# A change to a kernel

A Trainium2 kernel in raw Bass. Each change is traced through the code before it is run; then its result is given, and at the end why.

## The inputs

From the reference program:

~~~python
D_MODEL = 1024
BATCH = 1
SEQ = 256
DEPTH = 2
DEC_BATCH = 8
DEC_SEQ = 8
PAST_LEN = 1024
PAGE_SIZE = 128
D_MIX = D_MODEL
D_A = D_MIX // 2
H_A = 4
DV_A = D_A // H_A
DQK_A = DV_A // 2
D_B = D_MIX - D_A
H_B = 4
DK_B = D_B // H_B
DV_B = D_B // H_B
CONV_W = 4
CHUNK = 64
Q_BLOCK = 128
D_FF = 2816
N_EXPERTS = 8
TOP_K = 2
D_FF_E = 2816
ALPHA = (2 * DEPTH) ** 0.25
BETA_INIT = (8 * DEPTH) ** -0.25
LN_EPS = 1e-5
N_DENSE = (DEPTH + 1) // 2
N_MOE = DEPTH // 2
A_Q = 2 * H_A * DQK_A
A_K = 2 * H_A * DQK_A
A_V = H_A * DV_A
B_QKV = 3 * D_B
B_BETA = H_B
B_DECAY = H_B
B_GATE = D_B
D_IN = A_Q + A_K + A_V + B_QKV + B_BETA + B_DECAY + B_GATE
SPLIT_IDX = (A_Q, A_Q + A_K, A_Q + A_K + A_V, A_Q + A_K + A_V + B_QKV,
             A_Q + A_K + A_V + B_QKV + B_BETA, A_Q + A_K + A_V + B_QKV + B_BETA + B_DECAY)
kernel_name = 'hymba_diffattn_gdn_deepnorm_adaln_step'
~~~

The reference program's inputs, by name, type and shape:

~~~text
x_prompt: float32 [1, 256, 1024]
x_sample: float32 [8, 8, 1024]
cache_k: float32 [2, 80, 128, 4, 128]
cache_v: float32 [2, 80, 128, 4, 128]
state_conv: float32 [2, 8, 3, 1536]
state_delta: float32 [2, 8, 4, 128, 128]
page_table: int32 [8, 8]
c_prompt: float32 [1, 1024]
c_sample: float32 [8, 1024]
w_in: float32 [2, 1024, 3592]
w_out: float32 [2, 1024, 1024]
lam_params: float32 [2, 4, 64]
subln_a: float32 [2, 128]
conv_w: float32 [2, 4, 1536]
a_log: float32 [2, 4]
dt_bias: float32 [2, 4]
norm_b: float32 [2, 128]
ada_w: float32 [2, 1024, 6144]
ada_b: float32 [2, 6144]
ln1_g: float32 [2, 1024]
ln1_b: float32 [2, 1024]
ln2_g: float32 [2, 1024]
ln2_b: float32 [2, 1024]
dense_w_up: float32 [1, 1024, 5632]
dense_w_down: float32 [1, 2816, 1024]
moe_router: float32 [1, 1024, 8]
moe_router_b: float32 [1, 8]
moe_w_up: float32 [1, 8, 1024, 5632]
moe_w_down: float32 [1, 8, 2816, 1024]
~~~

## The kernel

This version passes the check below. Parts that the changes do not touch are left out, as marked.

~~~python
from contextlib import ExitStack
import math
import numpy as np
import concourse.bass as bass
from concourse import mybir
ALU = mybir.AluOpType
ACT = mybir.ActivationFunctionType
AX = mybir.AxisListType
F32 = mybir.dt.float32
I32 = mybir.dt.int32
P = 128
D = 1024
KT = D // P
# ... lines 14 to 16 left out
NS = NSEQ * DSEQ
# ... lines 18 to 27 left out
NE = 8
# ... lines 29 to 37 left out
TILES = [(0, 128), (128, 128), (256, 64)]
# ... lines 39 to 55 left out
C_ID, C_TRI, C_TRIS, C_SAME, C_LEV = 0, 128, 256, 320, 384
# ... lines 57 to 74 left out
XN = 512
# ... lines 76 to 80 left out
PARTS = [[(64, 2, 0, 0), (32, 4, 64, 64)], [(64, 2, 128, 0), (32, 4, 96, 64)]]
# ... lines 82 to 102 left out
def constant_tables():
# ... lines 104 to 110 left out
    for n, s in enumerate(LEVELS):
# ... lines 112 to 154 left out
def trunk_kernel(nc, x_p, x_s, cache_k, cache_v, st_conv, st_delta, ptab, c_p, c_s, w_in, w_out, lam_p,
# ... lines 156 to 158 left out
    with ExitStack() as ctx:
# ... lines 160 to 163 left out
        ps = ctx.enter_context(nc.psum_tensor("ps", [P, 8, 512], F32))
# ... lines 165 to 194 left out
        C = sb("C", [P, NC])
        onesm = sb("onesm", [P, P])
# ... lines 197 to 201 left out
        wr = sb("wr", [P, KT + 3, NE])
        small = sb("small", [P, 128])
        route = sb("route", [P, 3, 3, NE + 1])
        cls = sb("cls", [P, NE], I32)
        order = sb("order", [P, NE], I32)
# ... lines 207 to 209 left out
        brb = sb("brb", [P, NE])
# ... lines 211 to 252 left out
        hrow = cut(3 * D).rearrange("p (a n) -> p a n", a=3)
# ... lines 254 to 256 left out
        Sel, SelG = [cut(3 * XN).rearrange("p (a t) -> p a t", a=3) for _ in range(2)]
# ... lines 258 to 260 left out
        yout = hrow
# ... lines 262 to 271 left out
        tri = C[:, C_TRI:C_TRI + P]
# ... lines 273 to 379 left out
        s_hrT = sem("h_rows_psum")
        s_hr = sem("h_rows")
        s_sel = sem("experts_chosen")
        s_pos = sem("slots_counted")
        s_route = sem("routing_ready")
        s_tab2 = sem("late_tables_loaded")
        s_prep = sem("selection_ready")
# ... lines 387 to 401 left out
        s_fa = sem("expert_summed")
# ... lines 403 to 430 left out
        def by_code(eng, i, code):
            c = eng.value_load(cls[0:1, i:i + 1], min_val=0, max_val=8)
            leaves = LAYOUTS[i]
            def chain(k):
                if k == len(leaves) - 1:
                    code(leaves[k])
                    return
                with eng.If(c < k + 1):
                    code(leaves[k])
                with eng.Else():
                    chain(k + 1)
            chain(0)
# ... lines 443 to 445 left out
        def tables(sp):
# ... lines 447 to 458 left out
            for n, v in enumerate((ln1_g, ln1_b, ln2_g, ln2_b)):
# ... lines 460 to 462 left out
        def late_tables(sp):
# ... lines 464 to 474 left out
            ld_late(brb[:], m_rb[0:1, :].to_broadcast([P, NE]))
        N_TABLES, N_LATE = 16 * 15, 16 * 11
        @block.sync
        def _(sp):
# ... lines 479 to 492 left out
            def mlp(w_up, w_dn, pos, e=0):
# ... lines 494 to 497 left out
                for d in range(4):
                    for n, (f0, nf) in enumerate(DN_ROWS):
# ... lines 500 to 505 left out
            for l in range(DEPTH):
# ... lines 507 to 527 left out
                def v_pages(s):
                    numbers = [sp.value_load(pt_sb[0:1, bass.ds(s * NPG + p, 1)], min_val=0, max_val=NPOOL - 1) for p in range(NPG)]
                    for p, pg in enumerate(numbers):
# ... lines 531 to 543 left out
                else:
                    sp.wait_ge(s_route, 1)
                    for i, ranks in enumerate(STAGES):
                        ids = [sp.value_load(order[0:1, r:r + 1], min_val=0, max_val=NE - 1) for r in ranks]
                        ups = [mw_up[0, bass.ds(e, 1)].rearrange("o a b -> (o a) b") for e in ids]
                        dns = [mw_dn[0, bass.ds(e, 1)].rearrange("o a b -> (o a) b") for e in ids]
# ... lines 550 to 588 left out
        def _(pool):
            nc.gpsimd.memset(onesm[:], 1.0).then_inc(s_ones, 1)
# ... lines 591 to 602 left out
            for l in range(DEPTH):
# ... lines 604 to 607 left out
                def pages(s):
                    numbers = [pool.value_load(pt_sb[0:1, bass.ds(s * NPG + p, 1)], min_val=0, max_val=NPOOL - 1) for p in range(NPG)]
                    for p, pg in enumerate(numbers):
# ... lines 611 to 620 left out
                for p, pg in enumerate(numbers):
# ... lines 622 to 639 left out
            nc.gpsimd.memset(mixT[:], 0.0).then_inc(s_fa, KT)
            pool.wait_ge(s_fa, KT)
            pool.wait_ge(s_out, 16 * 8 * DEPTH)
            nc.gpsimd.memset(hrow[64:P, 2, :], 0.0).then_inc(s_hr, 1)
# ... lines 644 to 649 left out
        def _(pe):
# ... lines 651 to 670 left out
            def fill(n, b):
                for _ in range(n):
                    mm(ps[:, b, 0:P], onesm[:], mean1[:], start=True, stop=True)
            def two_tiles(w, b, rhs, n=NTOK, nk=KT, first=True, last=True):
                for o in range(2):
                    for k in range(nk):
                        m = mm(ps[:, b + o, 0:n], w[:, k, o * P:(o + 1) * P], rhs[:, k, 0:n],
                               start=(first and k == 0), stop=(last and k == nk - 1))
                return m
            def narrow(w, b, m=None):
                for k in range(KT):
                    g = 32 * (k % 4)
                    if m is not None:
                        h_block(m, k)
                    i = mm(ps[g:g + 32, b, 0:NTOK], w[:, k:k + 4, :].rearrange("p k n -> p (k n)"), hT[:, k, :],
                           start=(k < 4), stop=(k >= 4))
                i.then_inc(s_nar, 1)
            def narrow_rows(n, b):
                pe.wait_ge(s_narc, n + 1)
                for t, (c0, nt) in enumerate(TILES):
                    m = mm(ps[0:nt, b, 8 * t:8 * t + 8], lnv[:, c0:c0 + nt], C[:, C_GRP:C_GRP + 8], start=True, stop=True)
                return m
            def h_block(m, k):
                pe.wait_ge(s_h, KT * m + k + 1)
                pe.wait_ge(s_hs, 4 * m + k // 2 + 1)
            def first_tiles(w, b, m):
                for k in range(KT):
                    h_block(m, k)
                    for o in range(2):
                        i = mm(ps[:, b + o, 0:NTOK], w[:, k, o * P:(o + 1) * P], hT[:, k, :], start=(k == 0), stop=(k == KT - 1))
                return i
            def up(pos, e, nff, rhs, n):
                for j in range(UP):
                    b = 4 * (j % 2)
                    if j >= 2:
                        pe.wait_ge(s_ff, nff + j - 1)
                    w = take(pos + 2 * j, e)
                    (two_tiles(w, b, rhs, n) if j else first_tiles(w, b, 1)).then_inc(s_chunk, 1)
                    w = take(pos + 2 * j + 1, e)
                    two_tiles(w, b + 2, rhs, n).then_inc(s_chunk, 1)
                pe.wait_ge(s_ff, nff + UP)
            def dense():
                up(POS_MLP[0], 0, 0, hT, NTOK)
                for d in range(4):
                    for i, (f0, nf) in enumerate(DN_ROWS):
                        w = take(POS_MLP[0] + 2 * UP + 3 * d + i)
                        for o in range(2):
                            for k in range(nf):
                                m = mm(ps[:, 2 * d + o, 0:NTOK], w[:, k, o * P:(o + 1) * P], ff[:, f0 + k, :],
                                       start=(i == 0 and k == 0), stop=(i == 2 and k == nf - 1))
                        m.then_inc(s_chunk, 1 + (MLP_POS - MLP_CH if d == 3 and i == 2 else 0))
                    if d:
                        ln_mean(3, (2 * d - 2, 2 * d - 1))
            def take_moe(i, p, nk, W):
                pe.wait_ge(*moe_full(i, p))
# ... lines 726 to 735 stand in the diff
                n = segs[0][1]
                c, part, q = j // 4, j // 2 % 2, j % 2
                W = BGROUPS[c][1]
                if q == 0 and n <= 256:
                    if part == 0:
                        pe.wait_ge(s_bs, 6 * i + c)
                    else:
                        pe.wait_ge(s_bf, 6 * i + c)
                elif q == 0:
                    if part == 0:
                        pe.wait_ge(s_bf, 6 * i + c)
                    else:
                        pe.wait_ge(s_bs, 6 * i + c + 1)
                w = take_moe(i, up_turn(0, j), 4, W)
                for kk in range(4):
                    k = 4 * q + kk
                    if j < 2:
                        pe.wait_ge(s_xe, KT * i + max(k + 1, 2 if n <= 256 else 4))
                    for t in range(W // P):
                        if n <= 256:
                            m = mm(ps[:, 2 * part + t // 2, 256 * (t % 2):256 * (t % 2) + n], w[:, kk, t * P:(t + 1) * P], XEs[i][:, k, 0:n],
                                   start=(k == 0 and t % 2 == 0), stop=(k == KT - 1 and t % 2 == 1))
                        else:
                            for h in range(2):
                                m = mm(ps[:, 2 * h + t // 2, 256 * (t % 2):256 * (t % 2) + n // 2], w[:, kk, t * P:(t + 1) * P],
                                       XEs[i][:, k, n // 2 * h:n // 2 * (h + 1)],
                                       start=(k == 0 and t % 2 == 0), stop=(k == KT - 1 and t % 2 == 1))
                m.then_inc(s_chunk, 1)
            def small_up(segs, j, i):
                g, j = j // 8, j % 24
                c0, M = segs[1 + g // 3]
                G = groups_of(M)
                c, part, q = j // 8, j // 4 % 2, j % 4
                W = GROUPS[c][1]
                if q == 0:
                    pe.wait_ge(s_sf, 6 * i + g)
                w = take_moe(i, up_turn(1, 24 * (g // 3) + j), 2, W)
                for kk in range(2):
                    k = 2 * q + kk
                    if j == 0 and kk == 0:
                        pe.wait_ge(s_xe, KT * (i + 1))
                    x = XEs[i][:, k, c0:c0 + M]
                    if G == 1:
                        for t in range(W // P):
                            m = mm(ps[:, 4 + 2 * part + t // 4, (t % 4) * P:(t % 4) * P + M], w[:, kk, t * P:(t + 1) * P], x,
                                   start=(k == 0 and t % 4 == 0), stop=(k == KT - 1 and (t % 4 == 3 or t == W // P - 1)))
                    else:
                        m = columns_up(4 + part, M, G, c, k, x, w[:, kk, :])
                m.then_inc(s_chunk, 1)
            def columns_up(bank, M, G, c, k, x, w):
                W = GROUPS[c][1]
                if G == 4 and c == 2:
                    for r in range(2):
                        for g in range(4 - 2 * r):
                            m = mm(ps[M * g:M * (g + 1), bank, P * r:P * (r + 1)], x, w[:, 512 * r + P * g:512 * r + P * (g + 1)],
# ... lines 791 to 812 left out
            def down_big(segs, d, i):
# ... lines 814 to 816 left out
                for ff_ in range(nf):
# ... lines 818 to 823 left out
                    for r, (r0, nr) in enumerate(TILES):
# ... lines 825 to 833 left out
            def down_small(segs, d, i):
                e, d = d // 12, d % 12
                M = segs[1 + e][1]
# ... lines 837 to 853 left out
            def turn_rows(segs, i):
# ... lines 855 to 859 left out
                for r, nr in enumerate((P, segs[0][1] - P)):
# ... lines 861 to 908 left out
            def two_experts(segs, i):
                n_act, n_dve = 2 * i, 3 * i
                pack(segs, i)
                for x in range(2):
                    c0, n = segs[x]
                    for j in range(0, 24, 2):
# ... lines 915 to 927 left out
                        if n == 96:
                            for M, G, t0, _ in PARTS[x]:
                                for h in range(2):
# ... lines 931 to 933 left out
                                    for kk in range(2):
                                        k = 2 * (q + h) + kk
                                        m = columns_up(2 * part + (G == 4), M, G, c, k, XEs[i][:, k, t0:t0 + M], w[:, kk, :])
# ... lines 937 to 983 left out
                fill(10, 7)
# ... lines 985 to 995 left out
            fill(24, 7)
            pe.wait_ge(s_tab, N_TABLES)
            pe.wait_ge(s_ones, 10)
            for b, n in enumerate((100, 96, 64, 72)):
                m = tr(ps[:, 0, b * P:b * P + n], vrow[0:n, b, :], ident[0:n, 0:n])
            m.then_inc(s_vecT, 1)
            for k in range(KT):
                if k >= 4:
                    pe.wait_ge(s_lnin, k - 3)
                for t, (c0, nt) in enumerate(TILES):
# ... lines 1006 to 1027 left out
            for l in range(DEPTH):
# ... lines 1029 to 1036 left out
                fill(10, 3)
# ... lines 1038 to 1048 left out
                def value_rows(c, w, t):
                    c0, nt = TILES[t]
# ... lines 1051 to 1057 left out
                def l2_sums(b):
# ... lines 1059 to 1063 left out
                    for o in range(2):
                        m = mm(ps[:, 6 + o, 0:NTOK], onesm[:], ctmp[:, o, :], start=True, stop=True)
# ... lines 1066 to 1077 left out
                for t, (c0, nt) in enumerate(TILES):
# ... lines 1079 to 1105 left out
                for u, (h, qt) in enumerate(units):
# ... lines 1107 to 1220 left out
                fill(12, 7)
                pe.wait_ge(s_bt, l + 1)
                pe.wait_ge(s_l2d, 4 * (l + 1))
                def prepare(T):
                    c0, nt = TILES[T]
                    triT, same = tri, onesm[:]
# ... lines 1227 to 1245 left out
                def levels(tiles):
                    nt, w = P, len(tiles)
                    for v in range(7):
                        for x, T in enumerate(tiles):
                            i0 = 17 * l + w * v + x
                            LM_, X_ = c3(PREP[T][8], nt), c3(PREP[T][9], nt)
                            if v == 0:
                                X_ = ident.rearrange("p (o t) -> p o t", o=1).to_broadcast([P, H, P])
                                if x == 1:
                                    fill(16, 7)
# ... lines 1256 to 1263 left out
                        if 1 <= v <= H:
# ... lines 1265 to 1268 left out
                            mm(ps[:, 4 + g % 2, 0:NTOK], onesm[:], ctmp[:, g % 2, :], start=True, stop=True).then_inc(s_os, 1)
                        for x, T in enumerate(tiles if v else ()):
# ... lines 1271 to 1322 left out
                def prompt_right(T):
                    c0, nt = TILES[T]
# ... lines 1325 to 1329 left out
                def turn_right(T):
                    nt = TILES[T][1]
# ... lines 1332 to 1335 left out
                def new_values(T):
                    nt = TILES[T][1]
# ... lines 1338 to 1355 left out
                def norm_sum(T, b):
                    n = H * TILES[T][1]
                    pe.wait_ge(s_goq, 3 * l + T + 1)
                    mm(ps[:, b, 0:n], onesm[:], sG[:, 0:n], start=True, stop=True).then_inc(s_gos, 1)
                def meanwhile(ks, n):
# ... lines 1361 to 1363 left out
                    if l or not ks:
                        fill(n, 6)
                def all_outputs():
# ... lines 1367 to 1404 left out
                    m.then_inc(s_gR, 1)
                    sample_level(2, 1)
                    turn_right(2)
                    sample_level(2, 2)
                    if l == 0:
                        ada_turn(1, 0, 7)
                    new_values(2)
                    fill(2, 1)
                    n = 3 * l + 2
                    pe.wait_ge(s_gv, n + 1)
                    for h in range(H):
                        m = mm(ps[:, 4, h * P:h * P + NS], c3(vn, P)[0:NS, h, :], c3(QK2, NS)[0:NS, h, :], start=True, stop=True)
                    m.then_inc(s_gO, 1)
                    for h in range(H):
                        if h == 2:
                            if l == 0:
                                pe.wait_ge(*mods(1))
                            norm_sum(2, 7)
                        pe.wait_ge(s_gkm, H * l + h + 1)
                        if h >= 2:
                            pe.wait_ge(s_gSc, 34 * l + 2 + 8 * (h - 1))
                        for s in range(NSEQ):
                            m = mm(ps[:, (5, 2)[h % 2] + s // 4, (s % 4) * P:(s % 4 + 1) * P],
                                   kdm[h % 2][s // 4][:, (s % 4) * P:(s % 4 + 1) * P],
                                   c3(vn, P)[:, h, :], start=True, stop=True)
                        m.then_inc(s_gS, 1)
                prepare(0)
                fill(20, 7)
                pe.wait_ge(s_lm, 17 * l + 1)
                pe.wait_ge(s_gkd, 3 * l + 1)
                prepare(1)
                levels((0, 1))
                pe.wait_ge(s_g2c, 17 * l + 14)
                all_outputs()
                fill(10, 0)
                pe.wait_ge(s_mB, 3 * (l + 1))
                pe.wait_ge(s_mA, H * (l + 1))
                for c in range(4):
                    if c == 1:
                        pe.wait_ge(s_gSc, 34 * l + 34)
                    w = take(POS_WO[l] + c)
                    two_tiles(w, 2 * c, mixT).then_inc(s_chunk, 1)
                    if c:
                        ln_mean(4 * l + 1, (2 * c - 2, 2 * c - 1))
                ln(4 * l + 1, 6)
                ln(4 * l + 2)
                fill(10, 3)
                if l == 0:
                    dense()
                else:
                    narrow(wr, 7, 2 * l + 1)
                    narrow_rows(DEPTH, 6).then_inc(s_rt, 1)
                    def token_rows(t):
                        c0, nt = TILES[t]
                        for k in range(KT):
# ... lines 1460 to 1476 stand in the diff
                    for i in range(N_ST):
                        by_code(pe, i, lambda segs: (three_experts if i < 2 else two_experts)(segs, i))
                ln(4 * l + 3, 6 if l == 0 else 0)
            for k in range(KT):
                pe.wait_ge(s_lnin, KT * 8 + k + 1)
                for t, (c0, nt) in enumerate(TILES):
                    m = tr(ps[0:nt, 2 * t + k // 4, (k % 4) * P:(k % 4 + 1) * P], xT[:, k, c0:c0 + nt], ident)
                if k % 4 == 3:
                    m.then_inc(s_yT, 1)
        @block.scalar
        def _(act):
            A = nc.scalar.activation
            link = Chain(act, s_ca)
            def ln_exp_table():
                nc.scalar.preload_act_table_set("natural_log_exp_and_others")
            def ln_stats(n):
                for p in range(4):
                    act.wait_ge(s_xc, 4 * n + p + 1)
                    A(sq[:, 2 * p:2 * p + 2, :], xc[:, 2 * p:2 * p + 2, :], ACT.Square).then_inc(s_sq, 1)
                act.wait_ge(s_mean, 2 * n + 2)
                link(A(lnv[:], ps[:, 1, 0:NTOK], ACT.Ln, bias=cols[:, 0:1]))
                A(rstd[:, 0, :], lnv[:], ACT.Exp, scale=-0.5).then_inc(s_rstd, 1)
            def ln_mod(n, l, half):
                if n > 0:
                    ln_stats(n)
                act.wait_ge(*mods(l, half))
                for k in range(KT):
                    act.wait_ge(s_xn, 4 * n + k // 2 + 1)
                    A(hT[:, k, 0:SEQ], xc[:, k, 0:SEQ], ACT.Identity, scale=mod[:, l, 24 * half + 8 + k, 0:1],
                      bias=mod[:, l, 24 * half + k, 0:1]).then_inc(s_h, 1)
            def ln_post(n, l, half):
                ln_stats(n)
                for k in range(KT):
                    act.wait_ge(s_xn, 4 * n + k // 2 + 1)
                    c = 32 * half + 8 * l + k
                    A(xT[:, k, :], xc[:, k, :], ACT.Identity, scale=vecT[:, 2, c:c + 1],
                      bias=vecT[:, 2, c + 16:c + 17]).then_inc(s_lnin, 1)
            def rinv(out, psum, scale, bias, last):
                act.wait_ge(*last)
                link(A(lnv[:, 0:psum.shape[-1]], psum, ACT.Ln, scale=scale, bias=cols[:, 1:2]))
                return A(out, lnv[:, 0:psum.shape[-1]], ACT.Exp, scale=-0.5, **({"bias": bias} if bias is not None else {}))
            act.wait_ge(s_vecT, 1)
            act.wait_ge(s_ones, 10)
            cps = ps[:, 0, 3 * P:3 * P + 72]
            A(vecT[:, 0, 0:100], ps[:, 0, 0:100], ACT.Copy).then_inc(s_vec, 1)
            A(vecT[:, 1, 0:96], ps[:, 0, P:P + 96], ACT.Copy).then_inc(s_vec, 1)
            A(vecT[:, 2, 0:64], ps[:, 0, 2 * P:2 * P + 64], ACT.Copy).then_inc(s_vec, 1)
            link(A(siluC[:, :, 0:1], cps[:, 0:8].rearrange("p (k o) -> p k o", o=1), ACT.Silu))
            A(siluC[:, :, 1:9], cps[:, 8:72].rearrange("p (s k) -> p k s", k=8), ACT.Silu).then_inc(s_vec, 1)
            ln_exp_table()
            def mod_rows(l, q, bank):
                act.wait_ge(s_chunk, ada_pos(l, q, KT - 1) + 1)
                if l or q:
                    act.wait_ge(s_adT, 3 * l + q)
                A(mrow, ps[:, bank, :], ACT.Copy).then_inc(s_adE, 1)
            ln_stats(0)
            for l in range(DEPTH):
# ... lines 1534 to 1669 left out
                def decays(T):
                    c0, nt = TILES[T]
# ... lines 1672 to 1679 left out
                def decayed_keys(T):
                    nt = TILES[T][1]
# ... lines 1682 to 1690 left out
                def levels(tiles):
                    for v in range(1, 7):
                        for x, T in enumerate(tiles):
# ... lines 1694 to 1702 left out
                def right_rows(T):
                    nt = TILES[T][1]
# ... lines 1705 to 1710 left out
                def value_rows(T):
                    nt = TILES[T][1]
                    act.wait_ge(s_gV, 3 * l + T + 1)
                    A(vn[0:nt, :], ps[0:nt, 3 if T == 2 else 1, :], ACT.Copy).then_inc(s_gv, 1)
                def out_squares(T):
                    nt = TILES[T][1]
# ... lines 1717 to 1725 left out
                def out_rstd(T):
                    n = H * TILES[T][1]
# ... lines 1728 to 1766 left out
                def pack(segs, i):
                    N = columns(segs)
                    for k in range(KT):
                        act.wait_ge(s_xeT, KT * i + k + 1)
                        A(XEs[i][:, k, 0:N], ps[:, k, 0:N], ACT.Copy).then_inc(s_xe, 1)
# ... lines 1772 to 1796 left out
                def silu_small(segs, g, i):
                    M = segs[1 + g // 3][1]
# ... lines 1799 to 1808 left out
                def turn_small(segs, g, i):
                    M = segs[1 + g // 3][1]
# ... lines 1811 to 1840 left out
                def two_experts(segs, i):
                    pack(segs, i)
                    for x in range(2):
# ... lines 1844 to 1864 left out
                        if n == 96:
                            M, G, t0, _ = PARTS[x][0]
                            for g in range(G):
                                m = A(frow[t0 % P:t0 % P + M, t0 // P, 512 * g:512 * (g + 1)], ps[M * g:M * (g + 1), 4, :], ACT.Copy)
                        elif n == P:
                            m = A(frow[:, x, 0:512], ps[:, 4, :], ACT.Copy)
                        else:
                            r0, nr, b = TALL[x][0]
                            t0 = segs[x][0] + r0
                            m = A(frow[t0 % P:t0 % P + nr, t0 // P, :].rearrange("p (b n) -> p b n", b=2), ps[0:nr, b:b + 2, :], ACT.Copy)
# ... lines 1875 to 1885 left out
                else:
                    act.wait_ge(s_out, 16 * 8 * DEPTH)
                    for t, (c0, nt) in enumerate(TILES):
                        act.wait_ge(s_hrT, t + 1)
                        A(hrow[0:nt, t, :].rearrange("p (a n) -> p a n", a=2), ps[0:nt, 2 * t:2 * t + 2, :], ACT.Copy).then_inc(s_hr, 1)
                    act.wait_ge(s_rtm, 1)
                    A(small[:, 72:96], small[:, 72:96], ACT.Exp).then_inc(s_rte, 1)
                    act.wait_ge(s_route, 2)
                    for i in range(N_ST):
                        by_code(act, i, lambda segs: (three_experts if i < 2 else two_experts)(segs, i))
# ... lines 1896 to 1901 left out
        def _(dve):
# ... lines 1903 to 1965 left out
            for l in range(DEPTH):
# ... lines 1967 to 2014 left out
                def value_copies(c):
                    dve.wait_ge(s_chunk, POS_VO[l] + c + 1)
                    for t, (c0, nt) in enumerate(TILES):
# ... lines 2018 to 2114 left out
                def level_mask(T, v):
                    nt = TILES[T][1]
# ... lines 2117 to 2121 left out
                def decay_sums(T):
                    c0, nt = TILES[T]
# ... lines 2124 to 2138 left out
                def first_masks(T):
                    c0, nt = TILES[T]
                    n = 3 * l + T
                    Gb_, bbs_, QK_, XT_, qd_, kd_, DT_, LT_, LM_, X_, PP_ = PREP[T]
                    mask = (C[0:nt, C_TRIS:C_TRIS + nt] if T == 2 else tri).rearrange("p (o t) -> p o t", o=1).to_broadcast([nt, H, nt])
# ... lines 2144 to 2157 left out
                def level_update(T, v, lev, i0, i1):
                    nt = TILES[T][1]
# ... lines 2160 to 2174 left out
                def levels(tiles):
                    for v in range(7):
                        for x, T in enumerate(tiles):
# ... lines 2178 to 2182 left out
                def right_side(T):
                    c0, nt = TILES[T]
# ... lines 2185 to 2202 left out
                def mix(T):
                    c0, nt = TILES[T]
# ... lines 2205 to 2216 left out
                                                ALU.mult)
                        m.then_inc(s_gkm, 1)
                    dve.wait_ge(s_gR, 3 * l + 3)
                    dve.wait_ge(s_gkd, 3 * l + 3)
                    masked_keys(0)
                    masked_keys(1)
                    dve.wait_ge(s_gO, 3 * l + 3)
                    V.tensor_tensor(c3(oG, nt), c3(ps[:, 4, :], nt), c3(qd2, nt), ALU.add).then_inc(s_goa, 1)
                    if l == 0:
                        mod_add(1, 0, 7)
                    for h in range(H):
                        dve.wait_ge(s_gS, 6 * l + 3 + h)
                        for s in range(NSEQ):
                            V.scalar_tensor_tensor(out=Ss[:, s, h, :], in0=Ss[:, s, h, :], scalar=c3(Gb2, nt)[:, h, 8 * s + 7:8 * s + 8],
                                                   in1=ps[:, (5, 2)[h % 2] + s // 4, (s % 4) * P:(s % 4 + 1) * P], op0=ALU.mult, op1=ALU.add
                                                   ).then_inc(s_gSc, 1)
                        if h + 2 < H:
                            masked_keys(h + 2)
                        if h == 1:
                            mix(2)
                prepare(0)
                prepare(1)
                dve.wait_ge(s_out, 16 * (8 * l + 6))
                levels((0, 1))
                right_side(0)
                decay_sums(2)
                prompt_state(0)
                right_side(1)
                first_masks(2)
                kT = pB[:, 4:8, SEQ:NTOK]
                dve.wait_ge(s_g2c, 17 * l + 14)
                V.memset(kqp[:, :, NSEQ:NSEQ + 1, :], 0.0)
                for h in range(H):
                    V.tensor_copy(kqp[:, h, 0:NSEQ, 0:8], kT[:, h, :].rearrange("p (s t) -> p s t", t=DSEQ))
                    m = V.tensor_copy(kqp[:, h, 0:NSEQ, 8:16], c3(qd2, NS)[:, h, :].rearrange("p (s t) -> p s t", t=DSEQ))
                m.then_inc(s_kq, 1)
                mix(0)
                sample_level(0)
                prompt_state(1)
                sample_level(1)
                mix(1)
                right_side(2)
                sample_level(2)
                sample_states()
                for c in range(4):
                    dve.wait_ge(s_chunk, POS_WO[l] + c + 1)
                    if c == 0:
                        dve.wait_ge(s_xa, 2 * l + 1)
                    residual(ps[:, 2 * c:2 * c + 2, :], 2 * c, l, 0)
                ln(4 * l + 1)
                ln_mod(4 * l + 2, l, 1)
                dve.wait_ge(s_xa, 2 * l + 2)
                def swiglu(pos, e, n0, n, js):
                    for j in js:
                        dve.wait_ge(s_sil, n0 + j + 1)
# ... lines 2272 to 2278 stand in the diff
                    if segs[0][1] == 200:
                        V.memset(table[:, :, 200:224], 0.0)
                    for t in range(3):
# ... lines 2282 to 2293 stand in the diff
                    dve.wait_ge(s_bs, 6 * i + c + 1)
                    dve.wait_ge(*moe_done(i, up_turn(0, 4 * c + 3)))
                    if n <= 256:
                        m = V.tensor_tensor(ff[:, 4 * c:4 * c + nt, 0:n], silB[:, 0:nt, 0:n],
                                            ps[:, 2:2 + nt // 2, :].rearrange("p b (u n) -> p (b u) n", u=2)[:, :, 0:n], ALU.mult)
                    else:
                        for h in range(2):
                            t = slice(n // 2 * h, n // 2 * (h + 1))
                            m = V.tensor_tensor(ff[:, 4 * c:4 * c + nt, t], silB[:, 0:nt, t],
                                                ps[:, 2 * h:2 * h + nt // 2, :].rearrange("p b (u n) -> p (b u) n", u=2)[:, :, 0:n // 2], ALU.mult)
                    m.then_inc(s_bf, 1)
                def ff_columns(dst, gate, bank, G, c):
                    if G == 4 and c == 2:
                        V.tensor_tensor(dst[:, 0:P], gate[:, 0:P], ps[:, bank, 0:P], ALU.mult)
                        return V.tensor_tensor(dst[0:64, P:2 * P], gate[0:64, P:2 * P], ps[0:64, bank, P:2 * P], ALU.mult)
                    n = GROUPS[c][1] // G
                    return V.tensor_tensor(dst[:, 0:n], gate[:, 0:n], ps[:, bank, 0:n], ALU.mult)
                def ff_small(segs, g, i):
                    M = segs[1 + g // 3][1]
                    G, c = groups_of(M), g % 3
                    dve.wait_ge(s_ss, 6 * i + g + 1)
                    dve.wait_ge(*moe_done(i, up_turn(1, 8 * g + 7)))
                    if G == 1:
                        nt = GROUPS[c][1] // P
                        dst = stores[g // 3][:, 8 * c:8 * c + nt, 0:M]
                        m = V.tensor_tensor(dst, dst, ps[:, 6:8, :].rearrange("p b (u n) -> p (b u) n", u=4)[:, 0:nt, 0:M], ALU.mult)
                    else:
                        m = ff_columns(ffr, silS, 5, G, c)
                    m.then_inc(s_sf, 1)
                def small_rows(segs, e, i):
                    c0, M = segs[1 + e]
                    G = groups_of(M)
                    dve.wait_ge(*moe_done(i, down_turn(1, 12 * e + 11)))
                    for b, d, at, n in row_pieces(c0, M):
                        if G == 1:
                            m = V.tensor_copy(frow[d:d + n, b, :].rearrange("p (b n) -> p b n", b=2), ps[at:at + n, 6:8, :])
                        else:
                            w = D // G
                            for g in range(G):
                                m = V.tensor_copy(frow[d:d + n, b, w * g:w * (g + 1)], ps[M * g + at:M * g + at + n, 7, 0:w])
                    return m
                def three_experts(segs, i, ids):
                    select(segs, ids, SelG, 1).then_inc(s_prepg, 1)
                    for c in range(6):
                        ff_big(segs, c, i)
                        ff_small(segs, c, i)
                    small_rows(segs, 0, i).then_inc(s_fb, 1)
                    dve.wait_ge(*moe_done(i, down_turn(0, 11)))
                    if segs[0][1] <= 256:
                        V.tensor_copy(yT[:, 4:8, 0:segs[0][1]], ps[:, 2:4, :].rearrange("p b (u n) -> p (b u) n", u=2)[:, :, 0:segs[0][1]]).then_inc(s_fb, 1)
                        small_rows(segs, 1, i)
                        dve.wait_ge(s_tr, i + 1)
                        V.tensor_copy(frow[0:segs[0][1] - P, 1, :].rearrange("p (b n) -> p b n", b=2), ps[0:segs[0][1] - P, 2:4, :]).then_inc(s_fb, 1)
                    else:
                        for r, (r0, nr) in enumerate(TILES):
# ... lines 2349 to 2351 left out
                def two_experts(segs, i, ids):
                    select(segs, ids, SelG, 1).then_inc(s_prepg, 1)
                    for x in range(2):
# ... lines 2355 to 2370 left out
                        dve.wait_ge(*moe_done(i, SIDE * x + 35))
                        if n == 96:
                            M, G, t0, _ = PARTS[x][1]
                            for g in range(G):
                                m = V.tensor_copy(frow[t0 % P:t0 % P + M, t0 // P, 256 * g:256 * (g + 1)], ps[M * g:M * (g + 1), 5, 0:256])
                        elif n == P:
                            m = V.tensor_copy(frow[:, x, 512:1024], ps[:, 5, :])
                        else:
                            r0, nr, b = TALL[x][1]
                            t0 = segs[x][0] + r0
                            m = V.tensor_copy(frow[t0 % P:t0 % P + nr, t0 // P, :].rearrange("p (b n) -> p b n", b=2), ps[0:nr, b:b + 2, :])
                        m.then_inc(s_fb, 1)
                def stage(i):
                    if i == N_ST - 1:
                        for d in range(4):
                            dve.wait_ge(s_fa, KT * i + 2 * d + 2)
                            residual(mixT[:, 2 * d:2 * d + 2, :], 2 * d, l, 1, False)
                    if i + 1 < N_ST:
                        dve.wait_ge(s_xeT, KT * (i + 1))
                        prepare_stage(i + 1)
                    ids = ranked(i)
                    by_code(dve, i, lambda segs: (three_experts if i < 2 else two_experts)(segs, i, ids))
                    for k in range(KT if i < N_ST - 1 else 0):
                        dve.wait_ge(s_cb, KT * i + k + 1)
                        dve.wait_ge(s_fa, KT * (i + 1))
                        V.tensor_tensor(mixT[:, k, :], mixT[:, k, :], ps[:, k, 0:NTOK], ALU.add).then_inc(s_fa, 1)
                if l == 0:
                    swiglu(POS_MLP[0], 0, 0, NTOK, range(UP))
                    for d in range(4):
                        dve.wait_ge(s_chunk, POS_MLP[0] + 2 * UP + 3 * d + 3)
                        residual(ps[:, 2 * d:2 * d + 2, :], 2 * d, l, 1)
                else:
                    V.memset(route[:], 0.0)
                    V.memset(small[:, 64:96], 0.0)
                    dve.wait_ge(s_nar, DEPTH + 1)
                    V.tensor_copy(lnv[:], ps[:, 7, 0:NTOK]).then_inc(s_narc, 1)
                    dve.wait_ge(s_narc, DEPTH + 1)
                    dve.wait_ge(s_rt, 1)
                    lg = small[:, 72:96].rearrange("p (t e) -> p t e", e=8)
                    V.tensor_tensor(lg[:, 0:2, :], ps[:, 6, 0:16].rearrange("p (t e) -> p t e", e=8),
                                    brb[:].rearrange("p (o e) -> p o e", o=1).to_broadcast([P, 2, 8]), ALU.add)
                    link(V.tensor_tensor(small[0:NS, 88:96], ps[0:NS, 6, 16:24], brb[0:NS, :], ALU.add))
                    sel = route[:, 0, :, 0:NE]
                    pw3 = ctmp[:, 0, 0:192].rearrange("p (t i j) -> p t i j", t=3, i=8)
                    pw4 = ctmp[:, 1, 0:192].rearrange("p (t i j) -> p t i j", t=3, i=8)
                    low = C[:, C_LOW:C_LOW + 64]
                    lj = small[:, 72:96].rearrange("p (t o e) -> p t o e", t=3, o=1).to_broadcast([P, 3, 8, 8])
                    li = small[:, 72:96].rearrange("p (t e o) -> p t e o", t=3, o=1).to_broadcast([P, 3, 8, 8])
                    V.tensor_tensor(pw3, lj, li, ALU.is_equal)
                    link(V.tensor_tensor(pw4, lj, li, ALU.is_gt))
                    link(V.tensor_tensor(pw3, pw3, low.rearrange("p (o i j) -> p o i j", o=1, i=8).to_broadcast([P, 3, 8, 8]), ALU.mult))
                    link(V.tensor_tensor(pw3, pw3, pw4, ALU.add))
                    link(V.tensor_reduce(sel, pw3, AX.X, ALU.add))
                    V.tensor_scalar(sel, sel, 2.0, None, ALU.is_lt).then_inc(s_sel, 1)
                    dve.wait_ge(s_sel, 1)
                    link(V.tensor_reduce(small[:, 64:67], lg, AX.X, ALU.max))
# ... lines 2427 to 2433 stand in the diff
                    worth = ctmp[:, 0, 64:64 + 17 * 8].rearrange("p (i j) -> p i j", j=8)
                    cnt = small[:, 0:8].rearrange("p (o e) -> p o e", o=1).to_broadcast([P, 8, 8])
                    cnt9 = small[:, 0:8].rearrange("p (o e) -> p o e", o=1).to_broadcast([P, 9, 8])
                    own = small[:, 0:8].rearrange("p (e o) -> p e o", o=1).to_broadcast([P, 8, 8])
                    V.tensor_tensor(pw, cnt, own, ALU.is_equal)
                    link(V.tensor_tensor(pw2, cnt, own, ALU.is_gt))
# ... lines 2440 to 2447 stand in the diff
                    link(V.tensor_tensor(pick, rank, place, ALU.is_equal))
                    V.tensor_tensor(worth[:, 0:8, :], pick[:, 0:8, :], number, ALU.mult)
                    link(V.tensor_tensor(worth[:, 8:17, :], pick[:, 8:17, :], cnt9, ALU.mult))
                    link(V.tensor_reduce(small[:, 16:33], worth, AX.X, ALU.add))
                    V.tensor_scalar(order[:], small[:, 16:24], -1.0, None, ALU.add).then_inc(s_route, 1)
                    link(V.tensor_tensor(small[:, 33:42], small[:, 24:33], C[:, C_LIM:C_LIM + 9], ALU.is_gt))
# ... lines 2454 to 2459 stand in the diff
                    prepare_stage(0)
                    dve.wait_ge(s_rte, 1)
                    link(V.tensor_tensor(lg, lg, sel, ALU.mult))
                    link(V.tensor_reduce(small[:, 64:67], lg, AX.X, ALU.add))
                    link(V.reciprocal(small[:, 64:67], small[:, 64:67]))
                    link(V.tensor_tensor(route[:, 1, :, 0:NE], lg, mx, ALU.mult))
                    for i in range(N_ST):
                        stage(i)
                    for d in range(4):
                        dve.wait_ge(s_cb, KT * (N_ST - 1) + 2 * d + 2)
                        residual(ps[:, 2 * d:2 * d + 2, :], 2 * d, l, 1)
                ln(4 * l + 3)
            dve.wait_ge(s_yT, 1)
            for t, (c0, nt) in enumerate(TILES):
                V.tensor_copy(yout[0:nt, t, 0:512], ps[0:nt, 2 * t, :]).then_inc(s_yd, 1)
            dve.wait_ge(s_yT, 2)
            V.tensor_copy(yout[:, 1, 512:], ps[:, 3, :]).then_inc(s_yd, 1)
_INS = ['x_prompt', 'x_sample', 'cache_k', 'cache_v', 'state_conv', 'state_delta', 'page_table', 'c_prompt', 'c_sample',
        'w_in', 'w_out', 'lam_params', 'subln_a', 'conv_w', 'a_log', 'dt_bias', 'norm_b', 'ada_w', 'ada_b',
        'ln1_g', 'ln1_b', 'ln2_g', 'ln2_b', 'dense_w_up', 'dense_w_down', 'moe_router', 'moe_router_b', 'moe_w_up', 'moe_w_down']
_OUTS = [(1, SEQ, D), (NSEQ, DSEQ, D), (DEPTH, 1, SEQ, H, P), (DEPTH, 1, SEQ, H, P), (DEPTH, 1, 3, 1536), (DEPTH, 1, H, P, P),
         (DEPTH, NSEQ, DSEQ, H, P), (DEPTH, NSEQ, DSEQ, H, P), (DEPTH, NSEQ, 3, 1536), (DEPTH, NSEQ, H, P, P)]
def kernel(**inputs):
    import concourse.bacc as _bacc
    from concourse.bass_utils import run_bass_kernel_spmd as _run
    nc = _bacc.Bacc("TRN2", target_bir_lowering=False, num_devices=1)
    arrays, args = {}, []
    host = [(n, np.ascontiguousarray(inputs[n])) for n in _INS]
    host += list(zip(("table_c", "table_dp", "table_ds", "table_dn"), constant_tables()))
    for name, a in host:
        arrays[f"in_{name}_dram"] = a
        args.append(nc.dram_tensor(f"in_{name}_dram", a.shape, mybir.dt.from_np(a.dtype), kind="ExternalInput").ap())
    for i, shape in enumerate(_OUTS):
        args.append(nc.dram_tensor(f"out_{i}_dram", shape, F32, kind="ExternalOutput").ap())
    trunk_kernel(nc, *args)
    r = _run(nc, [arrays], core_ids=[0])
    return tuple(r.results[0][f"out_{i}_dram"] for i in range(len(_OUTS)))
~~~

## The check

Each version is built for the chip and then run in the instruction-level simulator with its race detector on. The run must end, and the outputs must be finite and agree with the reference within bounds. A version can fail by a data race, a semaphore race, a deadlock, NaN or inf, wrong values, a read of memory that it has not written, or a refusal by the build. The simulator fills memory that was never written with NaN and refuses most reads of bytes that still belong to an earlier tile.

## Change 1, to the kernel above

~~~diff
--- before.py
+++ after.py
@@ -726,10 +726,18 @@
                 return moe_slot(i, p, nk, W)
             def pack(segs, i):
                 N = columns(segs)
-                pe.wait_ge(s_prep, i + 1)
+                t0 = 0
+                if i == 0:
+                    pe.wait_ge(s_fa, KT)
+                    for t0 in range(2):
+                        pe.wait_ge(s_prep, t0 + 1)
+                        for k in range(KT):
+                            mm(ps[:, k, 0:N], hrow[:, t0, k * P:(k + 1) * P], Sel[:, t0, 0:N], start=(t0 == 0), stop=False)
+                    t0 = 2
+                pe.wait_ge(s_prep, i + 3)
                 for k in range(KT):
                     pe.wait_ge(s_fa, KT * i + k + 1)
-                    for t in range(3):
+                    for t in range(t0, 3):
                         m = mm(ps[:, k, 0:N], hrow[:, t, k * P:(k + 1) * P], Sel[:, t, 0:N], start=(t == 0), stop=(t == 2))
                     m.then_inc(s_xeT, 1)
             def big_up(segs, j, i):
@@ -1460,17 +1468,20 @@
                             m = tr(ps[0:nt, 2 * t + k // 4, (k % 4) * P:(k % 4 + 1) * P], hT[:, k, c0:c0 + nt], ident)
                         m.then_inc(s_hrT, 1)
                     token_rows(0)
+                    fill(9, 5)
                     pe.wait_ge(s_sel, 1)
+                    for u, (c0, nu) in enumerate(TILES):
+                        m = mm(ps[:, 6, 24:32], onesm[0:nu, :], route[0:nu, 0, u, 0:NE], start=(u == 0), stop=(u == 2))
+                    m.then_inc(s_pos, 1)
                     for t, (c0, nt) in enumerate(TILES):
                         for u in range(t + 1):
                             nu = TILES[u][1]
-                            mm(ps[0:nt, 7, 8 * t:8 * t + 8], onesm[0:nu, 0:nt] if u < t else tri[0:nt, 0:nt], route[0:nu, 0, u, 0:NE],
-                               start=(u == 0), stop=(u == t))
-                    for u, (c0, nu) in enumerate(TILES):
-                        m = mm(ps[:, 7, 24:32], onesm[0:nu, :], route[0:nu, 0, u, 0:NE], start=(u == 0), stop=(u == 2))
+                            m = mm(ps[0:nt, 7, 8 * t:8 * t + 8], onesm[0:nu, 0:nt] if u < t else tri[0:nt, 0:nt], route[0:nu, 0, u, 0:NE],
+                                   start=(u == 0), stop=(u == t))
                     m.then_inc(s_pos, 1)
                     token_rows(1)
                     token_rows(2)
+                    pe.wait_ge(s_route, 1)
                     fill(20, 6)
                     pe.wait_ge(s_hr, 4)
                     pe.wait_ge(s_route, 2)
@@ -2272,7 +2283,7 @@
                         dve.wait_ge(s_chunk, pos + 2 * j + 2 + e * MLP_POS)
                         b = 4 * (j % 2) + 2
                         V.tensor_tensor(ff[:, 2 * j:2 * j + 2, 0:n], sil[:, j % 2, :, 0:n], ps[:, b:b + 2, 0:n], ALU.mult).then_inc(s_ff, 1)
-                def select(segs, ids, table, what):
+                def select(segs, ids, table, what, tiles=False):
                     N = columns(segs)
                     if what and N % P:
                         V.memset(table[:, :, N:P * blocks_of(segs)], 0.0)
@@ -2282,12 +2293,14 @@
                         for (c0, n), e in zip(segs, ids):
                             col = lambda w: route[:, w, t, bass.ds(e, 1)]
                             m = V.tensor_scalar(table[:, t, c0:c0 + n], C[:, C_IOTA:C_IOTA + n], col(2), col(what), ALU.is_equal, ALU.mult)
+                        if tiles and t < 2:
+                            m.then_inc(s_prep, 1)
                     return m
                 def ranked(i):
                     return [dve.value_load(order[0:1, r:r + 1], min_val=0, max_val=NE - 1) for r in STAGES[i]]
                 def prepare_stage(i):
                     ids = ranked(i)
-                    by_code(dve, i, lambda segs: select(segs, ids, Sel, 0).then_inc(s_prep, 1))
+                    by_code(dve, i, lambda segs: select(segs, ids, Sel, 0, i == 0).then_inc(s_prep, 1))
                 def ff_big(segs, c, i):
                     n = segs[0][1]
                     nt = BGROUPS[c][1] // P
@@ -2427,7 +2440,7 @@
                     mx = small[:, 64:67].rearrange("p (t o) -> p t o", o=1).to_broadcast([P, 3, 8])
                     V.tensor_tensor(lg, lg, mx, ALU.subtract).then_inc(s_rtm, 1)
                     dve.wait_ge(s_pos, 1)
-                    link(V.tensor_copy(small[:, 0:8], ps[:, 7, 24:32]))
+                    link(V.tensor_copy(small[:, 0:8], ps[:, 6, 24:32]))
                     pw = ctmp[:, 0, 0:64].rearrange("p (i j) -> p i j", i=8)
                     pw2 = ctmp[:, 1, 0:64].rearrange("p (i j) -> p i j", i=8)
                     pick = ctmp[:, 1, 64:64 + 17 * 8].rearrange("p (i j) -> p i j", j=8)
@@ -2440,8 +2453,6 @@
                     link(V.tensor_tensor(pw, pw, low.rearrange("p (i j) -> p i j", i=8), ALU.mult))
                     link(V.tensor_tensor(pw, pw, pw2, ALU.add))
                     link(V.tensor_reduce(small[:, 8:16], pw, AX.X, ALU.add))
-                    V.tensor_copy(route[:, 2, 0:2, 0:NE], ps[:, 7, 0:16].rearrange("p (t e) -> p t e", e=8))
-                    V.tensor_copy(route[0:NS, 2, 2, 0:NE], ps[0:NS, 7, 16:24])
                     rank = small[:, 8:16].rearrange("p (o e) -> p o e", o=1).to_broadcast([P, 17, 8])
                     place = C[:, C_QV:C_QV + 17].rearrange("p (q o) -> p q o", o=1).to_broadcast([P, 17, 8])
                     number = C[:, C_IOTA:C_IOTA + 8].rearrange("p (o e) -> p o e", o=1).to_broadcast([P, 8, 8])
@@ -2454,6 +2465,9 @@
                     link(V.tensor_tensor(small[:, 33:42], small[:, 33:42], C[:, C_ADD:C_ADD + 9], ALU.mult))
                     link(V.tensor_reduce(small[:, 48:51], small[:, 33:42].rearrange("p (i j) -> p i j", i=N_ST), AX.X, ALU.add))
                     V.tensor_copy(cls[:, 0:N_ST], small[:, 48:51]).then_inc(s_route, 1)
+                    dve.wait_ge(s_pos, 2)
+                    V.tensor_copy(route[:, 2, 0:2, 0:NE], ps[:, 7, 0:16].rearrange("p (t e) -> p t e", e=8))
+                    link(V.tensor_copy(route[0:NS, 2, 2, 0:NE], ps[0:NS, 7, 16:24]))
                     dve.wait_ge(s_out, 16 * 8 * DEPTH)
                     dve.wait_ge(s_fa, KT)
                     dve.wait_ge(s_route, 2)
~~~

### Trace

1. Hunks in order.
- PE `pack`: for `i == 0`, tiles 0 and 1 are multiplied first into banks 0 to 7 under `s_prep` 1 and 2. The wait becomes `i + 3`, and the last loop runs `range(t0, 3)`.
- PE routing: `fill(9, 5)` is added. The counts move from bank 7 to bank 6, columns 24:32, and come first. `s_pos` now rises twice, and `s_route >= 1` precedes `fill(20, 6)`.
- DVE `select`: a `tiles` argument adds an `s_prep` increment after tiles 0 and 1. `prepare_stage` passes `i == 0`.
- DVE routing: counts are read from bank 6. The two copies into `route[:, 2]` move after the `cls` copy, behind `s_pos >= 2`, and the second is linked.

2. Does `s_prep` count correctly? In stage 0, `select` increments at t=0, t=1, and the caller's `.then_inc(s_prep, 1)` acts on the t=2 instruction, giving 3. `t < 2` keeps that last instruction from carrying two increments. Stage 1 adds one (4) and stage 2 one (5). PE waits 1, 2, 3 for i=0, then 4 for i=1 and 5 for i=2. Each `by_code` branch holds the same number of increments. All increments come from DVE, in queue order. No other printed wait names `s_prep`; left-out lines could hold one, but none is visible.

3. Accumulation in `pack`. At i=0, t0=0 each k opens bank k with `start=True`; t0=1 uses `start=False`. After the loop `t0 = 2`, so `range(2, 3)` gives t=2 with `start=(t == 0)` False and stop True. Each of the eight banks holds one open group, because k selects the bank. The PSUM page's warning about two open groups concerns the same bank and quadrant; between the first and last matmul of a bank no other `start=True` reaches it, since no fill or transpose sits inside `pack`. N stays within 512 columns, one bank. At i=1, t0 stays 0 and the three products are as before. The sum order per bank is unchanged, so the values are the same.

4. Are the banks free when the early products start? For i=0 the old per-bank wait was `KT * i + k + 1`, at most 8; `pe.wait_ge(s_fa, KT)` covers all eight. Banks 0 to 5 hold the transposed rows that ACT copies to `hrow`; PE waits `s_hr, 4` first, made of three ACT copies and one pool memset, so both the rows and the banks are ready. Bank 6 was last read by the counts copy. Bank 7 is the new danger: DVE copies `ps[:, 7, 0:16]` and `ps[0:NS, 7, 16:24]`. Both precede `prepare_stage(0)` on DVE, the second is linked, and PE touches bank 7 only after `s_prep >= 1`, attached to a later DVE instruction. That closes it.

5. Does PE read a part of `Sel` being written? At `s_prep` 1, DVE may write `Sel[:, 1]` while PE reads `Sel[:, 0, 0:N]`; these are disjoint columns. Within a tile the increment sits on the last segment's instruction, and the earlier segments precede it on DVE's strict FIFO. The gap memset of columns 200:224 covers `[:, :, ...]`, all tiles, and is issued before the t=0 writes. Rewriting for stage 1 waits `s_xeT` at KT; those eight increments follow each bank's t=2 product, after all stage 0 reads.

6. Bank 6 counts. `narrow_rows` wrote columns 0:24 there. DVE adds the bias from 0:16 and 16:24, the latter linked, then goes on to `s_sel`. PE waits `s_sel` before writing 24:32, so neither a collision nor lost logits arises: the start flag clears bits, not data, and the logits have been read anyway. Three matmuls, u=0,1,2, start at u=0 and stop at u=2, K of 128, 128, 64. DVE waits `s_pos >= 1` on the last of them. While DVE reads bank 6, PE goes on with bank 7 and then banks 2 to 5.

7. Does `fill(20, 6)` collide with that read? PE now waits `s_route >= 1`, raised by the `order` copy, which depends through linked operations on `small[:, 0:8]`. The bank 6 read is complete by then. This wait is needed and present.

8. Bank 7 ranks. Tiles t=0,1,2 run 1, 2, 3 matmuls, each group closed before the next opens, at columns 0, 8, 16. The old contents, the narrow sums, were copied to `lnv` before `s_narc`, which `narrow_rows` awaits. `m` in the inner loop is now bound, so the second increment lands on the t=2, u=2 product. DVE waits 2 before copying; nothing else in PE writes bank 7 until `pack`.

9. `fill(9, 5)`: bank 5 last fed the w_out residual at c=2, read by DVE before the LN that yields `s_h`, for which `narrow` waited. `token_rows(0)` uses banks 0 and 1; `token_rows(2)` rewrites bank 5 later on PE with its own start. No printed reader overlaps. The LN helper's own banks are partly left out; ACT's printed read is bank 1, and the fill follows that LN's results.

10. Moved copies into `route[:, 2]`: does anything read that plane earlier? The counts and ranks matmuls read `route[:, 0]`; `pick`, `worth`, `order` and `cls` use `small` and `ctmp`. The first visible reader is `col(2)` in `select`, after the copies. The first copy is unlinked but one linked DVE instruction follows it before use, and further waits stand between. Rows 64:128 of tile 2 remain zero from `V.memset(route[:], 0.0)`. Operands are DVE reads of fp32 PSUM, legal.

11. Deadlock: DVE needs `s_pos` 1 for `s_route` 1. PE raises `s_pos` 1 and 2 before it waits for `s_route`, needing only `s_sel`. DVE's `s_pos` 2 wait comes after `s_route` 2. ACT needs `s_hrT` 1 to 3, raised by PE before `s_route`. For stage 0, PE's `s_prep` waits inside `pack` need DVE, which awaits `s_out`, `s_fa` and `s_pos`, none of which depends on `pack`. No cycle. `s_pos` and `s_route` each have one incrementing engine.

12. Weighing: no fault was found. The riskiest new access is the early product into bank 7 while the rank copies read it, closed by `pe.wait_ge(s_prep, t0 + 1)` after the linked copy; second is `fill(20, 6)`, closed by `pe.wait_ge(s_route, 1)`. What remains uncertain is unseen waits on `s_prep` or `s_pos` and unseen readers of bank 5. The forecast is a pass.

Verdict before the run: it passes the check (chance of passing: 88 in 100).

### Result

The version passed the check.

## Why change 1 passed

A near version failed with a data race:

~~~text
PsumBankConflict: PSUM bank conflict (core 0): Activation READ(ps) and the earlier PE WRITE(ps) both use PSUM bank 5, partitions 0-31, and nothing orders them: the earlier instruction is PE instruction #4467 and engine Activation is only synchronized with PE instructions through #4457.
Prior Instruction I-8923 :  PE Matmult out=[dt.float32@ps_set+2560:[[4096, 128], [1, 128]]] in=[dt.float32@mean1_set:[[128, 128], [1, 128]], dt.float32@onesm_set:[[128, 128], [1, 128]]] start_tensor_calc=True stop_tensor_calc=True tile_size=(128, 128) tile_position=(0, 0) 
[cut]
~~~

From that version to this one:

~~~diff
--- before.py
+++ after.py
@@ -1482,5 +1482,6 @@
                     token_rows(1)
                     token_rows(2)
-                    fill(20, 5)
+                    pe.wait_ge(s_route, 1)
+                    fill(20, 6)
                     pe.wait_ge(s_hr, 4)
                     pe.wait_ge(s_route, 2)
~~~

The easiest place to break was the idle fill after `token_rows(2)`. For t=2, `token_rows` writes banks 4 and 5 (`2 * t + k // 4`), then raises `s_hrT`. ACT answers with a read of `ps[0:nt, 4:6, :]`. PE waits for that copy only later, at `pe.wait_ge(s_hr, 4)`.

The near version ran `fill(20, 5)` in that gap. Its message fits: a matmul of `onesm` and `mean1` at element offset 2560 = 5 × 512, so bank 5. It is PE instruction #4467, ten past #4457, the last one ACT was synchronized with. The message names no source line, but the earlier `fill(9, 5)` is covered by later `s_hrT` increments and stays in the version that passed, so `fill(20, 5)` is the source.

This version fills bank 6. The risk there is DVE's copy of `ps[:, 6, 24:32]`. `pe.wait_ge(s_route, 1)` orders it: that increment sits on the `order` copy, computed from `small[:, 0:8]` through linked operations. The earlier logits reads precede `s_sel`.

The deciding rule is the PSUM page's: two engines must not access one bank and quadrant at once, reads included. The message applies it by order: it reports the two accesses to one bank and quadrant because nothing orders them. The near version on a chip: not run.

The trace in hindsight. The forecast was right. Step 7 decided it: `fill(20, 6)` meets DVE's counts read, and `s_route` 1 orders the two. The recount holds: `s_prep` reaches 3, 4 and 5; the rank groups take 1, 2 and 3 matmuls; `s_hr` 4 is three ACT copies and one memset. Step 7 did not ask about bank 5, which ACT is still reading there; the near version's message shows that hazard. Step 9 rested partly on left-out LN lines for `fill(9, 5)`, and steps 2 and 12 on unseen waits and bank 5 readers; the pass settles those doubts for the simulator only.

To carry over. When a dummy matmul fill is moved or added, find the last reader of its bank on every other engine, and check that PE waits for that read before the fill, not merely before the next real use.
